# A change to a kernel

A Trainium2 kernel in Tile. Each change is traced through the code before it is run; then its result is given, and at the end why.

## The inputs

From the reference program:

~~~python
D_MODEL = 2048
BATCH = 1
SEQ = 256
DEPTH = 1
CHUNK = 64
N_HEADS_M = 4
HEAD_DIM_M = 256
D_M = N_HEADS_M * HEAD_DIM_M
N_HEADS_SB = 8
HEAD_DIM_SB = 128
D_SB = N_HEADS_SB * HEAD_DIM_SB
CONV_W = 4
D_FF = 5632
D_PLE = 256
Q_BLOCK = 128
ALPHA = (2.0 * DEPTH) ** 0.25
BETA = (8.0 * DEPTH) ** -0.25
LN_EPS = 1e-5
NEG_BIG = -1e30
F_BIAS_LO = 3.0
F_BIAS_HI = 6.0
IN_COLS = 4 * D_M + 2 * N_HEADS_M + 3 * D_SB + 2 * D_MODEL
kernel_name = "hybrid_mlstm_stickbreaking_macaron_deepnorm"
_drawn_inputs = setup_inputs
def setup_inputs(seed: int = 0) -> dict:
    key = jax.random.key(seed)
    ks = jax.random.split(key, 24)
    f32 = jnp.float32
    def nrm(k, shape, scale):
        return jax.random.normal(k, shape, f32) * scale
    col_scale = jnp.concatenate([
        jnp.ones((2 * D_M,), f32), jnp.full((D_M,), BETA, f32),
        jnp.ones((D_M + 2 * N_HEADS_M + 2 * D_SB,), f32), jnp.full((D_SB,), BETA, f32),
        jnp.ones((2 * D_MODEL,), f32)])
    f_bias = jnp.linspace(F_BIAS_LO, F_BIAS_HI, N_HEADS_M, dtype=f32)
    b_gates_m = jnp.concatenate([nrm(ks[5], (DEPTH, N_HEADS_M), 0.1),
                                 f_bias[None, :] + nrm(ks[6], (DEPTH, N_HEADS_M), 0.1)], axis=-1)
    return {
        "x": nrm(ks[0], (BATCH, SEQ, D_MODEL), 1.0),
        "p": nrm(ks[1], (DEPTH, BATCH, SEQ, D_PLE), 1.0),
        "ffn1_w1": nrm(ks[2], (DEPTH, D_MODEL, D_FF), D_MODEL ** -0.5),
        "ffn1_w3": nrm(ks[3], (DEPTH, D_MODEL, D_FF), D_MODEL ** -0.5),
        "ffn1_w2": nrm(ks[4], (DEPTH, D_FF, D_MODEL), BETA * D_FF ** -0.5),
        "ln1_g": 1.0 + nrm(ks[7], (DEPTH, D_MODEL), 0.02),
        "ln1_b": nrm(ks[8], (DEPTH, D_MODEL), 0.02),
        "w_in": nrm(ks[9], (DEPTH, D_MODEL, IN_COLS), D_MODEL ** -0.5) * col_scale,
        "b_gates_m": b_gates_m,
        "conv_m": nrm(ks[10], (DEPTH, CONV_W, 2 * D_M), CONV_W ** -0.5),
        "norm_m": 1.0 + nrm(ks[11], (DEPTH, D_M), 0.02),
        "w_up_m": nrm(ks[12], (DEPTH, D_M, D_MODEL), BETA * D_M ** -0.5),
        "w_up_sb": nrm(ks[13], (DEPTH, D_SB, D_MODEL), BETA * D_SB ** -0.5),
        "w_out": nrm(ks[14], (DEPTH, D_MODEL, D_MODEL), BETA * D_MODEL ** -0.5),
        "ln2_g": 1.0 + nrm(ks[15], (DEPTH, D_MODEL), 0.02),
        "ln2_b": nrm(ks[16], (DEPTH, D_MODEL), 0.02),
        "ffn2_w1": nrm(ks[17], (DEPTH, D_MODEL, D_FF), D_MODEL ** -0.5),
        "ffn2_w3": nrm(ks[18], (DEPTH, D_MODEL, D_FF), D_MODEL ** -0.5),
        "ffn2_w2": nrm(ks[19], (DEPTH, D_FF, D_MODEL), BETA * D_FF ** -0.5),
        "ln3_g": 1.0 + nrm(ks[20], (DEPTH, D_MODEL), 0.02),
        "ln3_b": nrm(ks[21], (DEPTH, D_MODEL), 0.02),
        "w_ple_gate": nrm(ks[22], (DEPTH, D_MODEL, D_MODEL), D_MODEL ** -0.5),
        "w_ple_proj": nrm(ks[23], (DEPTH, D_PLE, D_MODEL), D_PLE ** -0.5),
    }
def setup_inputs(seed=0):
    import zlib
    import numpy as np
    out = dict(_drawn_inputs(seed))
    spreads = {}
    factors = {'ln1_g': 3.088,
     'ln1_b': 2.885,
     'norm_m': 8.0,
     'ln2_g': 3.022,
     'ln2_b': 3.196,
     'ln3_g': 3.201,
     'ln3_b': 3.073}
    for name, (base, spread) in spreads.items():
        noise = np.random.default_rng([zlib.crc32(name.encode()), seed]).standard_normal(out[name].shape)
        drawn = base * np.exp(spread * noise) if base else spread * noise
        out[name] = jnp.asarray(drawn.astype(out[name].dtype))
    for name, factor in factors.items():
        out[name] = (out[name] * factor).astype(out[name].dtype)
    return out
~~~

## The kernel

This version passes the check below. Parts that the changes do not touch are left out, as marked.

~~~python
import heapq
from contextlib import ExitStack
import concourse.bass as bass
import concourse.tile as tile
from concourse import mybir
from concourse._compat import with_exitstack
F32 = mybir.dt.float32
F32R = mybir.dt.float32r
ACT = mybir.ActivationFunctionType
ALU = mybir.AluOpType
P = 128
S = 256
TT = S // P
D = 2048
FF = 5632
HM, DM = 4, 256
HS, DS = 8, 128
PLE = 256
ALPHA = 2.0 ** 0.25
EPS = 1e-5
COL = 512
PAGES = 51
TEMP_BUFS = 6
SEED_AHEAD = 5
HELD = {"ffn": (12, 6), "mix": (6, 6), "woven": (10, 6), "wide": (12, 6)}
RAW_EDGE, SPLIT_EDGE = 4, 11
EDGE = 6
SB_GROUPS = ((8, 9, 2, 3), (10, 11, 4, 5), (12, 13, 6, 7), (14, 15))
AHEAD = 3
PSUM_BUFS = 8
SKEW = 6
HEAD = 2
LAG = 12
TURNED = 30
WARM = 5
WARM2 = 6
TURN_GAP = 3.4
BANK_GAP = 3.0
STICK_GAP = 12.0
GATED_GAP = 16.0
DELAY = {
    "away": 5.0, "sig": 5.0, "form": 10.0, "form_step": 8.0, "ln_turn": 3.6, "ln_step": 2.1, "gb": 14.0, "h": 8.0, "silu": 6.0, "late": 9.0, "last": 5.0, "rest": 0.0, "mt": 3.2,
    "sbt": 4.6, "g0": 3.0, "g1": 4.0, "g2": 12.0, "cv0": 1.0, "cv1": 5.0, "cv2": 1.3,
    "m0": 4.0, "m1": 4.0, "m2": 2.0, "m3": 4.6, "m4": 4.6, "sa": 1.4, "s0": 6.5, "s1a": 4.0, "s1": 4.5, "s2": 3.0, "s3": 5.0, "s4": 5.5,
}
class Sched:
    def __init__(self):
        self.now = 0.0
        self.heap = []
        self.count = 0
        self.slots = []
    def spawn(self, gen, delay=0.0):
        self.count += 1
        heapq.heappush(self.heap, (self.now + delay, self.count, gen))
    def slot(self, delay, gap):
        due = self.now + delay
        for t in sorted(self.slots):
            if abs(t - due) < gap - 1e-9:
                due = t + gap
        self.slots = [t for t in self.slots if t > self.now - gap] + [due]
        return due - self.now
    def spaced(self, gen, delay, gap):
        self.spawn(gen, self.slot(delay, gap))
    def step(self):
        due, _, gen = heapq.heappop(self.heap)
        try:
            delay = next(gen)
        except StopIteration:
            return
        self.count += 1
        heapq.heappush(self.heap, (max(due, self.now) + delay, self.count, gen))
    def run(self):
        while self.heap and self.heap[0][0] <= self.now + 1e-9:
            self.step()
    def until(self, ready):
        while not ready():
            assert self.heap, "nothing left to run"
            self.step()
class ActT:
    def __init__(self, alloc, forms=None, later=False):
        self.alloc, self.soon = alloc, forms is not None and not later
        self.forms, self.whole = forms, {}
        self.tiles = {}
        self.left = {}
    def get(self, c, tt):
        if (c, tt) not in self.tiles:
            self.tiles[c, tt] = self.alloc()
            self.left[c, tt] = 4
        return self.tiles[c, tt]
    def mark(self, c, tt, n):
        self.left[c, tt] -= n
    def ready(self, c, tt):
        return self.left.get((c, tt)) == 0
def columns(name):
    if name != "w_in":
        return None
    sq, gates = 4 * DM * HM + 2 * HM, 4 * DM * HM
    out = [((c, COL),) for c in range(0, gates, COL)] + [((gates, 2 * HM + 2 * DS),)]
    for heads in SB_GROUPS:
        out.append(tuple((sq + h * DS, 2 * DS) for h in heads[::2]))
    return out + [((c, COL),) for c in range(sq + 2 * HS * DS, sq + 3 * HS * DS + 2 * D, COL)]
def laid_out(a, groups):
    import numpy as np
    rows, cols = a.shape
    parts = []
    for ranges in groups or [((c, COL),) for c in range(0, cols, COL)]:
        b = np.concatenate([a[:, c:c + n] for c, n in ranges], axis=1)
        parts.append(b.reshape(rows // (2 * P), 2, P, -1).transpose(0, 2, 1, 3).ravel())
    return np.concatenate(parts)
class Laid:
    def __init__(self, flat, rows, groups, cols=0):
        self.flat, self.at = flat, {}
        at = 0
        for ranges in groups or [((c, COL),) for c in range(0, cols, COL)]:
            n = sum(k for _, k in ranges)
            self.at[ranges] = at, n
            at += rows * n
    def page(self, r, col0, cols):
        at, n = self.at[tuple(col0) if isinstance(col0, list) else ((col0, cols),)]
        assert n == cols and r % (2 * P) == 0
        at += r * n
        return self.flat[at:at + 2 * P * n].rearrange("(p k c) -> p k c", k=2, c=n)
def whole(page):
    return page.rearrange("p k c -> p (k c)")
class Raw:
    def __init__(self, src, cols):
        self.src, self.cols, self.tile, self.early = src, cols, None, False
class Weight:
    def __init__(self, raw, loads, frees, make=None, after=None):
        self.raw, self.loads, self.frees, self.make, self.after = raw, loads, frees, make, after
        self.cols, self.uses, self.index, self.made, self.soon = raw.cols, 0, None, False, []
        self.by_load, self.needs = False, []
class Unit:
    def __init__(self, tile, tt, acc, act, chunk, sub, start, stop, done):
        self.tile, self.cols, self.tt, self.acc = tile, tile.cols, tt, acc
        self.act, self.chunk, self.sub = act, chunk, sub
        self.start, self.stop, self.done, self.onto, self.seed, self.closes = start, stop, done, False, None, True
        tile.uses += 1
class Boundary:
    pass
class Mode:
    def __init__(self, name):
        self.name = name
def weave(main, side):
    n = sum(u.cols for u in main if isinstance(u, Unit))
    out, at, seen = [], 0, 0
    for u in main:
        out.append(u)
        if isinstance(u, Unit):
            seen += u.cols
            while at < len(side) and at * n < seen * len(side):
                out.append(side[at])
                at += 1
    return out
def flat(pairs):
    return [u for p in pairs for u in p]
def skewed(pairs):
    return [p[0] for p in pairs] + [p[1] for p in pairs]
@with_exitstack
def kernel_body(
    ctx: ExitStack,
    tc: tile.TileContext,
    x, ffn1_w1, ffn1_w3, ffn1_w2, ln1_g, ln1_b, w_in, b_gates_m,
    w_up_m, w_up_sb, w_out, ln2_g, ln2_b, ffn2_w1, ffn2_w3, ffn2_w2, ln3_g, ln3_b,
    w_ple_gate, w_ple_proj, x_t, p_t, conv_t, gb1, gb2, gb3, out,
):
    nc = tc.nc
# ... lines 168 to 173 left out
    page_pool = ctx.enter_context(tc.tile_pool(name="page", bufs=PAGES))
    consts = ctx.enter_context(tc.tile_pool(name="consts", bufs=1))
    dram_pool = ctx.enter_context(tc.tile_pool(name="dram", bufs=1, space=bass.MemoryType.DRAM))
    temp_pool = ctx.enter_context(tc.tile_pool(name="temp", bufs=TEMP_BUFS))
    small = ctx.enter_context(tc.tile_pool(name="small", bufs=4))
    ps_pool = ctx.enter_context(tc.tile_pool(name="ps", bufs=PSUM_BUFS, space=bass.MemoryType.PSUM))
# ... lines 180 to 182 left out
    def temp():
        sched.until(lambda: temps[0] < TEMP_BUFS)
        temps[0] += 1
        return temp_pool.tile([P, COL], F32, name="temp", tag="temp")
    def drop(n=1):
        temps[0] -= n
    def bank(delay):
        return sched.slot(delay, BANK_GAP)
    def misc(shape):
        return ps_pool.tile(shape, F32, name="ms", tag="ps")
    def big(shape=(P, 1024)):
        return page_pool.tile(list(shape), F32, name="big", tag="page")
    def act_tile():
        return page_pool.tile([P, 2, 4, P], F32R, name="actT", tag="page")
# ... lines 197 to 199 left out
    def use_table(func):
        if func in tables and tables[func] != table[0]:
            table[0] = tables[func]
            nc.scalar.preload_act_table_set(table[0])
    def activate(out, in_, func, **kw):
        use_table(func)
        nc.scalar.activation(out, in_, func, **kw)
    ones = consts.tile([P, P], F32, name="ones")
    nc.vector.memset(ones[:], 1.0)
    ident = consts.tile([P, P], F32, name="ident")
    nc.gpsimd.affine_select(ident[:], ones[:], pattern=[[-1, P]], compare_op=ALU.is_equal,
                            fill=0.0, base=0, channel_multiplier=1)
    eps = consts.tile([P, 1], F32, name="eps")
    nc.vector.memset(eps[:], EPS)
    res = {}
    def xres(t, c0, n=COL):
        return res[t, c0 // 1024][:, c0 % 1024:c0 % 1024 + n]
    def load_x(c, ts):
        if c not in xT.whole:
            xT.whole[c] = big()
        n = slice(ts.start * COL, ts.stop * COL)
        at = c * P * 2 * COL + ts.start * P * COL
        nc.sync.dma_start(out=xT.whole[c][:, n], in_=x_t[at:at + len(ts) * P * COL].rearrange("(q n) -> q n", q=P))
    rows = {}
    def load_rows():
        for k in range(2):
            for t in range(TT):
                rows[t, k] = big()
                nc.sync.dma_start(out=rows[t, k][:], in_=x[t * P:(t + 1) * P, k * 1024:(k + 1) * 1024])
    away = dram_pool.tile([S, D], F32, name="away")
    def put_away(t, k):
        nc.sync.dma_start(out=away[t * P:(t + 1) * P, k * 1024:(k + 1) * 1024], in_=res.pop((t, k))[:])
        return
        yield
    def bring_back():
        for k in range(2):
            for t in range(TT):
                res[t, k] = big()
                nc.sync.dma_start(out=res[t, k][:], in_=away[t * P:(t + 1) * P, k * 1024:(k + 1) * 1024])
    tri = consts.tile([P, P], F32R, name="tri")
# ... lines 240 to 242 left out
    def make_tri():
        nc.scalar.copy(tri[:], lower)
        drop()
    bound = consts.tile([P, 1 + P], F32, name="bound")
# ... lines 247 to 249 left out
    def split_psum(hi, lo, ps):
        nc.scalar.copy(hi, ps)
        nc.vector.tensor_tensor(out=lo, in0=ps, in1=hi, op=ALU.subtract)
    def turn_four(ps, src):
        for k in range(4):
            nc.tensor.matmul(ps[:, k], src[:, k * P:(k + 1) * P], ident[:], is_transpose=True,
                             start=k == 0, stop=k == 3, skip_group_check=True)
    def transposed(src, act, c, t):
        ps = misc([P, 4, P])
        turn_four(ps, src)
        dst = act.get(c, t)
        whole = src[:, 0:COL].rearrange("q (k s) -> q k s", s=P)
        nc.scalar.copy(whole, ps[:])
        split_psum(dst[:, 0], dst[:, 1], whole)
        act.mark(c, t, 4)
# ... lines 265 to 279 left out
    def forms_later(act, c):
        act.whole[c] = big()
        for t in range(TT):
            hi, lo = (act.tiles[c, t][:, k].rearrange("q k s -> q (k s)") for k in range(2))
            nc.vector.tensor_tensor(out=act.whole[c][:, t * COL:(t + 1) * COL], in0=hi, in1=lo, op=ALU.add)
        yield 4.0
        yield from form_turn(act, c)
    def rows_of(w, r, col0, cols):
        return Raw(w.page(r, col0, cols), cols)
    def plain(raw):
        return Weight(raw, [raw], [raw])
    def group(w, rows, col0, cols, act, done, seed=None):
        accs = [{} for _ in range(TT)]
        pairs = []
        for i, r in enumerate(rows):
            tile = plain(rows_of(w, r, col0, cols))
            pairs.append([Unit(tile, t, accs[t], act, r // COL, r % COL // P,
                               i == 0, i == len(rows) - 1, done) for t in range(TT)])
            for u in pairs[-1]:
                u.onto = seed is not None
                u.seed = seed if i == 0 else None
        return pairs
    def seven(wa, ca, wb, cb, rows, cols, act, done, loaded, classical=()):
# ... lines 303 to 305 left out
        def unit(m, i, tile, src, half, sub):
            onto = m in (2, 4)
            u = Unit(tile, half, accs[m], src, i, sub, i == quads[0] and not onto,
                     i == quads[-1] and not (onto and classical), lambda ps, t, m=m: done(m, ps))
            u.onto, u.closes = onto, m not in ((1, 7, 3, 5) if classical else (1, 7))
            return u
        def plus(out, a, b):
            def make():
                nc.vector.tensor_tensor(out=out.tile[:, :, :cols], in0=a.tile[:, :, :cols], in1=b.tile[:, :, :cols],
                                        op=ALU.add)
            return make
        def plus_load(out, src):
            def make():
                nc.gpsimd.dma_start(out=whole(out.tile[:]), in_=whole(src), accum_op=ALU.add)
            return make
        one, rest, twos, fours, then = [], [], [], [], []
        for i in quads:
# ... lines 323 to 325 left out
            if i in loaded[0]:
                m5 = Weight(b11, [], [], plus_load(b11, b12.src), m1)
                m5.by_load = True
                m1.soon.append(m5)
            else:
                m5 = Weight(b11, [b12], [], plus(b11, b11, b12), m1)
            if i in loaded[1]:
                assert i in loaded[0]
                m7 = Weight(b12, [b12], [b12], plus_load(b12, b22.src), m1)
                m7.by_load = b12.early = True
                (m6 if i != quads[0] else m1).soon.append(m7)
            else:
                m7 = Weight(b12, [b12, b22] if i in loaded[0] else [b22], [b12], plus(b12, b12, b22),
                            m1 if i in loaded[0] else m5)
            m6 = Weight(b11, [b22] if i in loaded[1] else [], [], plus(b11, b11, b22), m5)
            m2 = Weight(b21, [b21], [])
            m4 = Weight(b11, [], [b11, b21], plus(b11, b11, b21), m6)
# ... lines 343 to 348 left out
        for i in range(len(quads) + 1):
            then += twos[i:i + 1] + (fours[i - 1:i] if i else [])
        for w, c, banks in ((wa, ca, (2, 4)), (wb, cb, (3, 5))):
            for i in classical:
# ... lines 353 to 363 left out
    def in_line(pairs):
        out = []
        for head, first, then in pairs:
            at = max(len(out) - 4, 0)
            out = out[:at] + head + out[at:] + first + then
        return out
    def both7(w, ca, cb, act, dest, ready, loaded):
        r, held = {}, {}
        def put(k, t, a, b, op):
            nc.vector.tensor_tensor(out=r[k, t], in0=a, in1=b, op=op)
        def rest():
            z = r[1, 1] = dest(1, 1)
            nc.vector.scalar_tensor_tensor(out=z, in0=held[7], scalar=-1.0, in1=r[1, 0],
                                           op0=ALU.mult, op1=ALU.subtract)
            nc.vector.tensor_tensor(out=held[7], in0=held[7], in1=r[0, 1], op=ALU.add)
            ready(1, 1)
            return
            yield
        def done(m, ps):
            held[m] = ps
            if m == 1:
                r[0, 1] = dest(0, 1)
                nc.scalar.copy(r[0, 1], ps)
            elif m == 2:
                r[0, 0] = dest(0, 0)
                nc.scalar.copy(r[0, 0], ps)
                ready(0, 0)
            elif m == 6:
                r[1, 0] = dest(1, 0)
                put(0, 1, ps, r[0, 1], ALU.add)
                put(1, 0, held[5], r[0, 1], ALU.add)
                sched.spawn(rest(), DELAY["rest"])
            elif m == 4:
                nc.scalar.copy(r[0, 1], ps)
                ready(0, 1)
            elif m == 3:
                sched.until(lambda: (1, 1) in r)
                put(1, 0, ps, r[1, 0], ALU.subtract)
                ready(1, 0)
        return seven(w, ca, w, cb, D, COL, act, done, loaded)
    program = []
    def mode(name):
        program.append(Mode(name))
    def boundary(name):
        program.append(Boundary())
        mode(name)
    class Norm:
        def __init__(self, g, b, gb, act, wait, away=None):
            self.gb_in = gb
            self.g_in, self.b_in, self.act, self.wait, self.away = g, b, act, wait, away
            self.whole, self.scaled = set(), set()
            self.stats, self.half = {}, {}
        def load(self):
            use_table(ACT.Sqrt)
            self.g = [big(), big()]
            self.gb = small.tile([P, 32], F32, name="gbT", tag="gbT", bufs=2)
            nc.sync.dma_start(out=self.gb[:], in_=self.gb_in)
            for k in range(2):
                ks = slice(k * 1024, (k + 1) * 1024)
                nc.sync.dma_start(out=self.g[k][:], in_=self.g_in[ks].partition_broadcast(P))
        def chunk(self, t, c):
            if t not in self.stats:
                self.stats[t] = small.tile([P, 4, 6], F32, name="stats", tag="stats", bufs=2)
            nc.vector.bn_stats(out=self.stats[t][:, c], in_=xres(t, c * COL))
            if c == 3:
                sched.spawn(self.finish(t))
        def finish(self, t):
            mv = small.tile([P, 2], F32, name="mv", tag="mv")
            nc.vector.bn_aggr(out=mv[:], in_=self.stats[t][:])
            rstd = small.tile([P, 1], F32, name="rstd", tag="rstd")
# ... lines 434 to 442 left out
        def turn(self, t, c):
# ... lines 444 to 446 left out
            if act.soon:
                if c not in act.whole:
                    act.whole[c] = big()
                whole = act.whole[c][:, t * COL:(t + 1) * COL]
            else:
                whole = temp()[:]
            whole = whole.rearrange("q (k s) -> q k s", s=P)
# ... lines 454 to 475 left out
                self.whole.update([(t, c), (t, c ^ 1)])
                if self.away:
                    sched.spawn(self.away(t, k), DELAY["away"])
            return
            yield
    def ffn(w1, w3, w2, act, norm, skew=True, ahead=(), before=None):
        fresh = before is None
        n = FF // COL
        hT = ActT(act_tile)
        def turn(src, c, t):
            transposed(src, hT, c, t)
            drop()
            return
            yield
        def up(c):
            s = {}
            def gate(ps, t):
                s[t] = temp()
                activate(s[t][:], ps, ACT.Silu)
            def hidden(ps, t):
                nc.vector.tensor_tensor(out=s[t][:], in0=ps, in1=s[t][:], op=ALU.mult)
                sched.spaced(turn(s[t], c, t), DELAY["h"] + 2.0 * t, TURN_GAP)
            return group(w1, range(0, D, 2 * P), c * COL, COL, act, gate), group(w3, range(0, D, 2 * P), c * COL, COL, act, hidden)
        def up7(c):
            r, held = {}, {}
            def both(out, a, b, op):
                nc.vector.tensor_tensor(out=out, in0=a, in1=b, op=op)
            def done(m, ps):
                held[m] = ps
                if m == 1:
                    r["u"] = temp()
                    nc.scalar.copy(r["u"][:], ps)
                elif m == 2:
                    r["g0"] = temp()
                    activate(r["g0"][:], ps, ACT.Silu)
                elif m == 6:
                    u, v, z = r["u"], temp(), temp()
                    both(u[:], ps, u[:], ALU.add)
                    both(v[:], held[5], u[:], ALU.add)
                    r["v"], r["z"] = v, z
                    sched.spawn(rest(), DELAY["rest"])
                elif m == 4:
                    activate(r["u"][:], ps, ACT.Silu)
                    sched.spawn(late(r["u"], r["v"], r["z"], r["g0"]), DELAY["late" if c < n - 1 else "last"])
                elif m == 3:
                    sched.until(lambda: "rest" in r)
                    both(r["v"][:], ps, r["v"][:], ALU.subtract)
            def rest():
                both(r["z"][:], held[7], r["v"][:], ALU.add)
                both(held[7], held[7], r["u"][:], ALU.add)
                r["rest"] = True
                return
                yield
            def late(u, v, z, g0):
                both(v[:], v[:], g0[:], ALU.mult)
                nc.vector.scalar_tensor_tensor(out=z[:], in0=z[:], scalar=-1.0, in1=u[:], op0=ALU.mult, op1=ALU.mult)
                drop(2)
                sched.spaced(turn(v, c, 0), DELAY["h"], TURN_GAP)
                sched.spaced(turn(z, c, 1), DELAY["h"] + 2.0, TURN_GAP)
                return
                yield
            return seven(w1, c * COL, w3, c * COL, D, COL, act, done, (range(c == 1, 4), range(1, 4)))
        def up74(c, classical):
            r, held = {}, {}
            def both(out, a, b, op):
                nc.vector.tensor_tensor(out=out, in0=a, in1=b, op=op)
            def done(m, ps):
                held[m] = ps
                if m == 1:
                    r["u"] = temp()
                    nc.scalar.copy(r["u"][:], ps)
                elif m == 6:
                    r["v"] = temp()
                    both(r["u"][:], ps, r["u"][:], ALU.add)
                    both(r["v"][:], held[5], r["u"][:], ALU.add)
                    nc.vector.scalar_tensor_tensor(out=held[5], in0=held[7], scalar=-1.0, in1=r["v"][:],
                                                   op0=ALU.mult, op1=ALU.subtract)
                    both(held[7], held[7], r["u"][:], ALU.add)
                    drop()
                elif m == 3:
                    both(ps, ps, r["v"][:], ALU.subtract)
                    drop()
                elif m in (-2, -4):
                    r[m] = temp()
                    activate(r[m][:], ps, ACT.Silu)
                elif m in (-3, -5):
                    x = r[m + 1]
                    both(x[:], ps, x[:], ALU.mult)
                    sched.spaced(turn(x, c, int(m == -5)), DELAY["h"] + 2.0 * (m == -5), TURN_GAP)
            return seven(w1, c * COL, w3, c * COL, D, COL, act, done, (range(1, 4), range(1, 4)), classical)
        def down(*chunks):
            pairs = []
            for g in range(D // COL):
                def put(ps, t, g=g):
                    if fresh and 0 in chunks:
                        if (t, g // 2) not in res:
                            res[t, g // 2] = big()
                        nc.scalar.copy(xres(t, g * COL), ps)
                    elif fresh and n - 2 in chunks:
                        nc.vector.scalar_tensor_tensor(out=xres(t, g * COL), in0=rows[t, g // 2][:, g % 2 * COL:(g % 2 + 1) * COL],
                                                       scalar=2.0 * ALPHA, in1=ps, op0=ALU.mult, op1=ALU.add)
                    elif n - 1 in chunks:
                        activate(xres(t, g * COL), ps, ACT.Copy, scale=0.5)
                        norm.chunk(t, g)
                    else:
                        nc.scalar.copy(xres(t, g * COL), ps)
                def seed(ps, t, g=g):
                    if 0 in chunks:
                        assert (t, g) in before.whole
                        activate(ps, xres(t, g * COL), ACT.Copy, scale=2.0 * ALPHA)
                    else:
                        nc.scalar.copy(ps, xres(t, g * COL))
                pairs += group(w2, [c * COL + r for c in chunks for r in (0, 2 * P)], g * COL, COL, hT, put,
                               None if fresh and 0 in chunks else seed)
            return pairs
        gate, hidden = up(0)
        program.extend((skewed(gate[:SKEW]) if skew else flat(gate[:SKEW])) + flat(gate[SKEW:]))
        side = in_line([up74(1, (2, 3))] + [up7(c) for c in range(2, n)])
        program.extend(flat(hidden)[:HEAD])
        program.extend(weave(flat(hidden)[HEAD:], side[:24]) + side[24:TURNED])
        main, side = flat(down(0)), side[TURNED:]
        for c in range(1, n - 2, 2):
            at = 56 + (LAG - TURNED) * (c == 1)
            program.extend(weave(main, side[:at]))
            main, side = flat(down(c, c + 1)), side[at:]
        program.extend(weave(main, side))
        if fresh:
            program.append(load_rows)
        program.append(norm.load)
        program.extend(ahead)
        tail = down(9) + down(10)
        program.extend(flat(tail[:-SKEW]) + skewed(tail[-SKEW:]))
        boundary("mix")
    xT = ActT(act_tile, ActT(act_tile))
    def start(c, t):
        dst = xT.get(c, t)
        split_psum(dst[:, 0], dst[:, 1],
                   xT.whole[c][:, t * COL:(t + 1) * COL].rearrange("q (k s) -> q k s", s=P))
        xT.mark(c, t, 4)
        if t == TT - 1:
            sched.spawn(form_turn(xT, c), DELAY["form"] + DELAY["form_step"] * c)
        return
        yield
    x1T = ActT(act_tile, ActT(act_tile), True)
    norm1 = Norm(ln1_g[0], ln1_b[0], gb1, x1T, (24.0, 3.0), put_away)
    ffn(*ffn1, xT, norm1, skew=False, ahead=[lambda: mixer_setup()])
    st = {}
    flags = set()
    def mixer_setup():
        st["sel"] = big()[0:HM, 0:HM * P].rearrange("q (h s) -> q h s", s=P)
        nc.vector.memset(st["sel"], 1.0)
        nc.gpsimd.affine_select(st["sel"], st["sel"], pattern=[[-1, HM], [0, P]], compare_op=ALU.is_equal,
                                fill=0.0, base=0, channel_multiplier=1)
        st["cw"] = small.tile([P, 72], F32, name="cw", bufs=1)
        nc.sync.dma_start(out=st["cw"][:], in_=conv_t)
        st["bi"] = small.tile([HM, 1], F32, name="bi", bufs=1)
        st["bf"] = small.tile([HM, 1], F32, name="bf", bufs=1)
        bg = b_gates_m[0].rearrange("(a h) -> a h", h=HM)
        nc.sync.dma_start(out=st["bi"][:], in_=bg[0].rearrange("(h o) -> h o", o=1))
        nc.sync.dma_start(out=st["bf"][:], in_=bg[1].rearrange("(h o) -> h o", o=1))
    def wait(*names):
        while not all(f in flags for f in names):
            yield 0.6
    sq0 = 2 * DM * HM + 2 * DM * HM + 2 * HM
    def sb_columns(ps, t, heads):
        n = len(heads) * DS
        stage = temp()
        nc.scalar.copy(stage[:, :n], ps[:, :n])
        sched.spaced(sb_turn(t, stage, heads), DELAY["sbt"], BANK_GAP)
    def sv_dest(k, t):
        if ("sv", t) not in st:
            st["sv", t] = big()
        return st["sv", t][:, k * COL:(k + 1) * COL]
    def sv_ready(k, t):
        flags.update(("sv", t, 4 * k + h) for h in range(4))
    def sb_turn(t, stage, heads):
        ps = misc([P, 4, P])
        for k in range(len(heads)):
            nc.tensor.transpose(ps[:, k], stage[:, k * P:(k + 1) * P], ident[:])
        for k in range(0, len(heads), 2):
            name, h = ("sq", "sk")[heads[k] // 8], heads[k] % 8
            if (name, "T", h // 4) not in st:
                st[name, "T", h // 4] = big().rearrange("q (h s) -> q h s", s=S)
            nc.scalar.copy(st[name, "T", h // 4][:, h % 4:h % 4 + 2, t * P:(t + 1) * P], ps[:, k:k + 2])
            flags.update([(name, t, h), (name, t, h + 1)])
        drop()
        return
        yield
    stage_g = {}
    def gates_done(ps, t):
        stage_g[t] = small.tile([P, 2 * HM], F32, name="gst", tag="gst", bufs=2)
        nc.scalar.copy(stage_g[t][:], ps[:, 0:2 * HM])
        sb_columns(ps[:, 2 * HM:], t, (0, 1))
        if t == TT - 1:
            sched.spawn(gates(), DELAY["g0"])
    def gates():
        ps = misc([HM, 2, S])
        for k in range(2):
            for t in range(TT):
                nc.tensor.transpose(ps[:, k, t * P:(t + 1) * P], stage_g[t][:, k * HM:(k + 1) * HM], ident[:])
        rows = big()
        ig, zf, sp, zero = (rows[0:HM, k * S:(k + 1) * S] for k in range(4))
        nc.vector.memset(zero, 0.0)
        nc.vector.tensor_scalar(out=ig, in0=ps[:, 0], scalar1=st["bi"][:, 0:1], scalar2=None, op0=ALU.add)
        nc.vector.tensor_scalar(out=zf, in0=ps[:, 1], scalar1=st["bf"][:, 0:1], scalar2=None, op0=ALU.add)
        yield DELAY["g0"]
        activate(sp, zf, ACT.Abs)
        activate(sp, sp, ACT.Exp, scale=-1.0)
        activate(sp, sp, ACT.Ln, bias=ones[0:HM, 0:1])
        yield DELAY["g1"]
        nc.vector.scalar_tensor_tensor(out=zf, in0=zf, scalar=0.0, in1=sp, op0=ALU.min, op1=ALU.subtract)
        nc.vector.tensor_tensor_scan(out=sp, data0=ones[0:HM, 0:1].broadcast_to([HM, S]), data1=zf,
                                     initial=0.0, op0=ALU.mult, op1=ALU.add)
        nc.vector.tensor_tensor(out=ig, in0=ig, in1=sp, op=ALU.subtract)
        nc.vector.tensor_tensor_scan(out=zf, data0=zero, data1=ig,
                                     initial=-3.0e38, op0=ALU.add, op1=ALU.max)
        nc.vector.tensor_tensor(out=sp, in0=sp, in1=zf, op=ALU.add)
        st["M"] = zf
        yield DELAY["g2"]
        ps = misc([P, 2, TT, HM])
        for k, src in enumerate((ig, sp)):
            for t in range(TT):
                nc.tensor.transpose(ps[:, k, t], src[:, t * P:(t + 1) * P], ident[0:HM, 0:HM])
        st["a"] = small.tile([P, TT, HM], F32, name="aT", bufs=1)
        st["em"] = small.tile([P, TT, HM], F32, name="em", bufs=1)
        nc.vector.tensor_copy(out=st["a"][:], in_=ps[:, 0])
        yield DELAY["g0"]
        activate(st["em"][:], ps[:, 1], ACT.Exp, scale=-1.0)
        flags.add("gates")
    def qk_done(which, g):
        stage = {}
        def done(ps, t):
            stage[t] = temp()
            nc.scalar.copy(stage[t][:], ps)
            if t == TT - 1:
                sched.spawn(conv(which, g, stage), DELAY["cv0"])
        return done
    def conv(which, g, stage):
        for e in range(2):
            h = 2 * g + e
# ... lines 716 to 720 left out
            if ("qk", h) not in st:
                st["qk", h] = page_pool.tile([P, 2, 2, S], F32, name="qk", tag="page")
            acc = temp().rearrange("q (k s) -> q k s", s=S)
            def w(j, k):
                b = j * 16 + 8 * which + 2 * h + k
                return st["cw"][:, b:b + 1]
# ... lines 727 to 739 left out
    def v_done(g):
        def done(ps, t):
            st["v", t, g] = big()[:, 0:2 * (DM + 1)].rearrange("q (h d) -> q h d", d=DM + 1)
            nc.scalar.copy(st["v", t, g][:, :, DM:], ones[:, 0:2].rearrange("q (h d) -> q h d", d=1))
            nc.scalar.copy(st["v", t, g][:, :, 0:DM], ps.rearrange("q (h d) -> q h d", d=DM))
            flags.add(("v", t, g))
        return done
    def mo_dest(k, t):
        if ("mo", t) not in st:
            st["mo", t] = big()
        return st["mo", t][:, k * COL:(k + 1) * COL]
    def sigmoids(parts):
        for a, flag in parts:
            activate(a, a, ACT.Sigmoid)
            flags.add(flag)
        return
        yield
    def in_two(tile, flag):
        have = []
        def ready(k, t):
            have.append((tile(t)[:, k * COL:(k + 1) * COL], flag(k, t)))
            if len(have) % 2 == 0:
                sched.spawn(sigmoids(have[-2:]), DELAY["sig"])
        return ready
    mo_ready = in_two(lambda t: st["mo", t], lambda k, t: ("mo", t, k))
    ymT, ysbT = ActT(act_tile), ActT(act_tile)
    def diag(tl):
        return tl[:, 0:512].rearrange("q (a s) -> q a s", s=S)[:, :, 0:P]
    def causal(tl, strict):
        b = bound[:, 1 - strict:1 - strict + P].rearrange("q (a s) -> q a s", a=1).broadcast_to([P, 2, P])
        nc.vector.tensor_tensor(out=diag(tl), in0=diag(tl), in1=b, op=ALU.min)
    ym_away = dram_pool.tile([2 * TT * P, 2 * 4 * P], F32, name="ymaway")
    def ym_rows(c, t):
        r = (c * TT + t) * P
        return ym_away[r:r + P, :].rearrange("p (k a q) -> p k a q", k=2, a=4)
    def put_ym_away(c, t):
        nc.sync.dma_start(out=ym_rows(c, t), in_=ymT.tiles.pop((c, t))[:].bitcast(F32))
        return
        yield
    def bring_ym_back(units):
        def one(c, t):
            ymT.tiles[c, t] = act_tile()
            nc.sync.dma_start(out=ymT.tiles[c, t][:].bitcast(F32), in_=ym_rows(c, t))
        out = []
        for i in range(0, len(units), 4):
            out += [lambda i=i: one(i // 8, i // 4 % 2)] + units[i:i + 4] if i < 16 else units[i:i + 4]
        return out
    def mlstm(h):
# ... lines 788 to 806 left out
        mv = small.tile([P, TT, 2], F32, name="hmv", tag="hmv")
        r = small.tile([P, TT], F32, name="hr", tag="hr")
        den = small.tile([P, TT], F32, name="den", tag="den", bufs=2)
# ... lines 810 to 812 left out
        for t in range(TT):
# ... lines 814 to 818 left out
            nc.scalar.copy(den[:, t:t + 1], ps[:, DM:])
            yield DELAY["m2"] if t else bank(DELAY["m2"])
        nc.vector.tensor_scalar(out=r[:], in0=den[:], scalar1=-1.0, scalar2=None, op0=ALU.mult)
        nc.vector.tensor_tensor(out=r[:], in0=den[:], in1=r[:], op=ALU.max)
# ... lines 823 to 829 left out
        for t in range(TT):
            stats = small.tile([P, 6], F32, name="hst", tag="hst")
            nc.vector.bn_stats(out=stats[:], in_=hs[:, t])
            nc.vector.bn_aggr(out=mv[:, t], in_=stats[:])
        rstd = small.tile([P, TT, 1], F32, name="hrs", tag="hrs")
# ... lines 835 to 878 left out
        n = slice(0, 3 * P)
        activate(z[:, n], ps[:], ACT.Copy, scale=DS ** -0.5)
        activate(sp[:, n], ps[:], ACT.Abs, scale=DS ** -0.5)
        yield DELAY["sa"]
        activate(sp[:, n], sp[:, n], ACT.Exp, scale=-1.0)
        activate(sp[:, n], sp[:, n], ACT.Ln, bias=ones[:, 0:1])
        yield DELAY["s0"]
        nc.vector.scalar_tensor_tensor(out=sp[:, n], in0=z[:, n], scalar=0.0, in1=sp[:, n], op0=ALU.max, op1=ALU.add)
        causal(sp, 1)
        yield DELAY["s1a"]
        halves = act_tile()
        hi, lo = (halves[:, k].rearrange("q a s -> q (a s)") for k in range(2))
        nc.scalar.copy(hi[:, n], sp[:, n])
        nc.vector.tensor_tensor(out=lo[:, n], in0=sp[:, n], in1=hi[:, n], op=ALU.subtract)
        yield bank(DELAY["s1"])
        ps = misc([P, 3 * P])
        nc.tensor.matmul(ps[:], tri[:], hi[:, n], start=True, stop=False)
        nc.tensor.matmul(ps[:], tri[:], lo[:, n], start=False, stop=False)
        nc.tensor.matmul(ps[:, P:2 * P], ones[:], sp[:, 2 * P:3 * P], start=False, stop=True)
        nc.vector.tensor_tensor(out=z[:, n], in0=z[:, n], in1=ps[:], op=ALU.subtract)
        drop()
        yield DELAY["s2"]
        activate(z[:, n], z[:, n], ACT.Exp)
        yield DELAY["s3"]
        causal(z, 1)
        yield bank(DELAY["s4"])
        ps = misc([P, S])
        for s in range(2):
            nc.tensor.matmul(ps[:, P * s:], st["sv", s][:, h * DS:(h + 1) * DS], z[:, 256 * s:256 + P * s],
                             start=(s == 0), stop=(s == 1))
        parts = [(ysbT.get(h // 4, t)[:, :, h % 4], ps[:, t * P:(t + 1) * P]) for t in range(TT)]
        for dst, src in parts:
            nc.scalar.copy(dst[:, 0], src)
        for dst, src in parts:
            nc.vector.tensor_tensor(out=dst[:, 1], in0=src, in1=dst[:, 0], op=ALU.subtract)
        for t in range(TT):
            ysbT.mark(h // 4, t, 1)
        drop()
    def in_sequence(gens):
        for g in gens:
            yield from g
    head = group(w_in, range(0, D, 2 * P), 0, COL, x1T, qk_done(0, 0))
    program.extend(skewed(head[:SKEW]) + flat(head[SKEW:]))
    program.extend(flat(group(w_in, range(0, D, 2 * P), 4096, 2 * HM + 2 * DS, x1T, gates_done)))
    for which, g in ((0, 1), (1, 0), (1, 1)):
        program.extend(flat(group(w_in, range(0, D, 2 * P), which * 1024 + g * COL, COL, x1T, qk_done(which, g))))
        if which == 0:
            program.append(lambda: [sched.spawn(forms_later(x1T, c), 4.0 + 12.0 * c) for c in range(4)])
    program.append(lambda: [sched.spawn(in_sequence([mlstm(a), mlstm(a + 1)])) for a in (0, 2)])
    def v(g):
        return flat(group(w_in, range(0, D, 2 * P), 2048 + g * COL, COL, x1T, v_done(g)))
    def sb(*heads):
        col0 = [(sq0 + h * DS, 2 * DS) for h in heads[::2]]
        return flat(group(w_in, range(0, D, 2 * P), col0, len(heads) * DS, x1T,
                          lambda ps, t: sb_columns(ps, t, heads)))
    heads = iter(range(HS))
    def lane():
        for h in heads:
            yield from stick(h)
    mergedT = ActT(act_tile)
    ga0 = sq0 + 3 * HS * DS
    gt = {}
    def gate_done(g, half):
        def done(ps, t):
            if (g, t) not in gt:
                gt[g, t] = big()
            activate(gt[g, t][:, half * COL:(half + 1) * COL], ps, ACT.Sigmoid)
            flags.add(("gate", g, t, half))
        return done
    def merged(g, t):
        return gt[g // 2 * 2, t][:, g % 2 * COL:(g % 2 + 1) * COL]
    def up_done(g, half, last):
        def done(ps, t):
            sched.until(lambda: ("gate", g, t, half) in flags)
            a = gt[g, t][:, half * COL:(half + 1) * COL]
            nc.vector.tensor_tensor(out=a, in0=ps, in1=a, op=ALU.mult)
            if last:
                nc.vector.tensor_tensor(out=merged(g, t), in0=gt[g, t][:, 0:COL], in1=gt[g, t][:, COL:], op=ALU.add)
                if g == 3:
                    sched.spawn(merge_turn(g, t), DELAY["mt"])
        return done
    def merge_turn(g, t):
        transposed(merged(g, t), mergedT, g, t)
        return
        yield
    def branch(g, half):
        return flat(group(w_in, range(0, D, 2 * P), ga0 + half * D + g * COL, COL, x1T, gate_done(g, half)))
    def ups(g, swap=False):
        parts = [flat(group(w_up_m, range(0, HM * DM, 2 * P), g * COL, COL, ymT, up_done(g, 0, swap))),
                 flat(group(w_up_sb, range(0, HS * DS, 2 * P), g * COL, COL, ysbT, up_done(g, 1, not swap)))]
        if swap:
            parts.reverse()
        return parts[0] + parts[1]
    every = (range(4), range(4))
    def gate_dest(g):
        def dest(k, t):
            if (g, t) not in gt:
                gt[g, t] = big()
            return gt[g, t][:, k * COL:(k + 1) * COL]
        return dest
    later = (range(1, 4), range(1, 4))
    def pair(g):
        return both7(w_in, ga0 + g * COL, ga0 + D + g * COL, x1T, gate_dest(g), in_two(lambda t: gt[g, t], lambda k, t: ("gate", g, t, k)), every)
    program.append(lambda: [sched.spawn(lane()) for _ in range(2)])
    program.append(lambda: sched.spawn(in_sequence([gated(h) for h in range(HM)])))
    gate = branch(0, 1)
    main = v(0) + v(1) + sb(*SB_GROUPS[0]) + sb(*SB_GROUPS[1]) + [Mode("wide")] + sb(*SB_GROUPS[2]) + sb(*SB_GROUPS[3]) + [lambda: sched.spawn(lane())] + branch(0, 0) + gate[:4] + bring_ym_back(gate[4:] + ups(0)) + ups(1) + ups(2)
    mode("woven")
    program.extend(weave(main, in_line([both7(w_in, sq0 + 2 * HS * DS, sq0 + 2 * HS * DS + COL, x1T, sv_dest, sv_ready, later),
                                   both7(w_in, 3072, 3072 + COL, x1T, mo_dest, mo_ready, every), pair(1), pair(2), pair(3)])))
    mode("mix")
    program.append(bring_back)
    program.append(lambda: [sched.spawn(merge_turn(g, t), 1.0 + 2.0 * g + t) for g in range(3) for t in range(TT)])
    program.extend(ups(3))
    x2T = ActT(act_tile, ActT(act_tile))
    norm2 = Norm(ln2_g[0], ln2_b[0], gb2, x2T, (46.0, 4.0))
    def out_done(g):
        def done(ps, t):
            assert (t, g) in norm1.whole
            xs = xres(t, g * COL)
            nc.vector.scalar_tensor_tensor(out=xs, in0=xs, scalar=ALPHA, in1=ps, op0=ALU.mult, op1=ALU.add)
            norm2.chunk(t, g)
        return done
    for g in range(4):
        pairs = group(w_out, range(0, D, 2 * P), g * COL, COL, mergedT, out_done(g))
        if g == 3:
            program.extend(flat(pairs[:-SKEW]) + skewed(pairs[-SKEW:]))
        else:
            program.extend(flat(pairs))
        if g == 1:
            program.append(norm2.load)
    boundary("ffn")
    x3T = ActT(act_tile)
    norm3 = Norm(ln3_g[0], ln3_b[0], gb3, x3T, (10.0, 3.0))
    ffn(*ffn2, x2T, norm3, before=norm2)
    pT = ActT(act_tile)
    proj = {}
    def load_p():
        raw = temp()
        nc.sync.dma_start(out=raw[:], in_=p_t)
        for t in range(TT):
            sched.spawn(turn_p(raw.rearrange("q (t k s) -> q t k s", t=TT, s=P), t), 8.0)
    def turn_p(raw, t):
        dst = pT.get(0, t)
        split_psum(dst[:, 0, 0:2], dst[:, 1, 0:2], raw[:, t])
        pT.mark(0, t, 4)
        if t == TT - 1:
            drop()
        return
        yield
    def proj_done(g):
        def done(ps, t):
            if (g // 2, t) not in proj:
                proj[g // 2, t] = big()
            nc.scalar.copy(proj[g // 2, t][:, (g % 2) * COL:(g % 2 + 1) * COL], ps)
        return done
    def ple_done(g, n):
        def done(ps, t):
            sched.until(lambda: (t, g) in norm3.whole)
            ys = [temp()[:, :n] for _ in range(COL // n)]
            for k, y in enumerate(ys):
                activate(y, ps[:, k * n:(k + 1) * n], ACT.Sigmoid)
            for k, y in enumerate(ys):
                c0 = g * COL + k * n
                nc.vector.tensor_tensor(out=y, in0=y, in1=proj[c0 // 1024, t][:, c0 % 1024:c0 % 1024 + n], op=ALU.mult)
                nc.vector.tensor_tensor(out=y, in0=y, in1=xres(t, c0, n), op=ALU.add)
                nc.sync.dma_start(out=out[t * P:(t + 1) * P, c0:c0 + n], in_=y)
                drop()
        return done
    at = len(program) - 24
    program.insert(at, load_p)
    for g in range(4):
        program.extend(flat(group(w_ple_proj, range(0, PLE, 2 * P), g * COL, COL, pT, proj_done(g))))
    for g, n in enumerate((COL, COL, COL, COL // 2)):
        pairs = group(w_ple_gate, range(0, D, 2 * P), g * COL, COL, x3T, ple_done(g, n))
        program.extend(flat(pairs) if n == COL else flat(pairs[:-2]) + skewed(pairs[-2:]))
    def warm(n):
        ps = misc([P, P])
        for _ in range(n):
            nc.tensor.matmul(ps[:], ones[:], ones[:], start=True, stop=True)
    warm(WARM)
    weights, edges, modes = [], [], [(0, "ffn")]
    for u in program:
        if isinstance(u, Boundary):
            edges.append(len(weights))
        elif isinstance(u, Mode):
            modes.append((len(weights), u.name))
        elif isinstance(u, Unit) and u.tile.index is None:
            u.tile.index = len(weights)
            weights.append(u.tile)
    raws = []
    for r in (r for w in weights for r in w.loads):
        raws.insert(len(raws) - (AHEAD if r.early else 0), r)
    splits = {}
    pos = {"load": 0, "split": 0, "at": 0, "raw": 0}
    def at_edge(j):
        return any(-EDGE <= j - e < EDGE for e in edges)
    def limits(j):
        if at_edge(j):
            return RAW_EDGE, SPLIT_EDGE
        return HELD[[m for e, m in modes if e <= j][-1]]
    def pieces(j):
        return [slice(0, 1), slice(1, 2)] if j < 2 else [slice(0, 2)]
    def loads(most=len(raws)):
        while pos["load"] < most and pos["raw"] < (4 if pos["at"] < 6 else limits(pos["split"])[0]):
            j = pos["load"]
            r = raws[j]
            r.tile = page_pool.tile([P, 2, COL], F32, name="raw", tag="page")
            dst, src = r.tile[:, :, :r.cols], r.src
            if r.cols == COL:
                dst, src = whole(dst), whole(src)
            nc.sync.dma_start(out=dst, in_=src)
            pos["load"] += 1
            pos["raw"] += 1
    def make(j):
        if j >= len(weights):
            return
        w = weights[j]
        if w.after is not None and w.after.index >= pos["split"]:
            return
        if w.make and not w.made and not w.by_load and all(r.tile is not None for r in w.loads + w.needs):
            w.make()
            w.made = True
    def split_one():
        j = pos["split"]
        w = weights[j]
        make(j)
        assert w.made or not w.make
        r = w.raw.tile[:, :, :w.cols]
        splits[j] = [page_pool.tile([P, 2, COL], F32R, name="split", tag="page") for _ in range(2)]
        hi, lo = (h[:, :, :w.cols] for h in splits[j])
# ... lines 1110 to 1126 left out
    def splits_due():
        most = pos["at"] + 3 if pos["at"] < 8 else len(weights)
        while pos["split"] < most and len(splits) < limits(pos["split"])[1]:
            split_one()
            if at_edge(pos["split"]):
                break
    for c in range(4):
        if c == 0:
            loads(1)
            for t in range(TT):
                load_x(0, range(t, t + 1))
        else:
            load_x(c, range(TT))
        for t in range(TT):
# ... lines 1141 to 1149 left out
    live = set()
    def open_bank(u):
        u.acc["ps"] = ps_pool.tile([P, COL], F32, name="mm", tag="ps")
        live.add(id(u.acc))
        if u.seed:
            u.seed(u.acc["ps"][:, :u.cols], u.tt)
    def seeds_due(n):
        for u in units[n:n + SEED_AHEAD]:
            if u.seed and "ps" not in u.acc and len(live) < PSUM_BUFS - 1:
                open_bank(u)
# ... lines 1160 to 1194 left out
_INS = ["x", "ffn1_w1", "ffn1_w3", "ffn1_w2", "ln1_g", "ln1_b", "w_in", "b_gates_m",
        "w_up_m", "w_up_sb", "w_out", "ln2_g", "ln2_b", "ffn2_w1", "ffn2_w3", "ffn2_w2", "ln3_g", "ln3_b",
        "w_ple_gate", "w_ple_proj"]
_OUTS = [((1, S, D), "float32")]
def columns_first(x, p, conv_m, norm_m, **rest):
    import numpy as np
    blocks = np.asarray(x).reshape(TT, P, 4, 4, P).transpose(2, 0, 4, 3, 1)
    out = {"x_t": np.concatenate([blocks[0].ravel(), blocks[1:].transpose(0, 2, 1, 3, 4).ravel()]),
           "p_t": np.asarray(p).reshape(TT, P, 2, P).transpose(3, 0, 2, 1).reshape(P, COL),
           "conv_t": np.concatenate([np.asarray(conv_m).reshape(-1, P), np.asarray(norm_m).reshape(-1, P)]).T}
    for n in (1, 2, 3):
        out[f"gb{n}"] = np.concatenate([np.asarray(rest[f"ln{n}_{v}"]).reshape(-1, P) for v in "gb"]).T
    return out
def kernel(**inputs):
# ... lines 1209 to 1213 left out
    for name in _INS:
# ... lines 1215 to 1218 left out
        args.append(nc.dram_tensor(f"in_{name}_dram", a.shape, mybir.dt.from_np(a.dtype), kind="ExternalInput").ap())
    for name, a in columns_first(**inputs).items():
        arrays[f"in_{name}_dram"] = a = np.ascontiguousarray(a)
        args.append(nc.dram_tensor(f"in_{name}_dram", a.shape, mybir.dt.from_np(a.dtype), kind="ExternalInput").ap())
    for i, (shape, dtype) in enumerate(_OUTS):
        dt = mybir.dt.from_np(np.dtype(dtype))
        args.append(nc.dram_tensor(f"out_{i}_dram", shape, dt, kind="ExternalOutput").ap())
# ... lines 1226 to 1230 left out
~~~

## The check

Each version is built for the chip and then run in the instruction-level simulator with its race detector on. The run must end, and the outputs must be finite and agree with the reference within bounds. A version can fail by a data race, a semaphore race, a deadlock, NaN or inf, wrong values, a read of memory that it has not written, or a refusal by the build. The simulator fills memory that was never written with NaN and refuses most reads of bytes that still belong to an earlier tile. Tile gives a tile its slot at its first write; tiles of one tag take their slots in the order in which the code first writes them, while other ready work may be reordered; a deadlock over slots is found when the kernel is built.

## Change 1, to the kernel above

~~~diff
--- before.py
+++ after.py
@@ -22,16 +22,15 @@
 PAGES = 51
 TEMP_BUFS = 6
 SEED_AHEAD = 5
-HELD = {"ffn": (12, 6), "mix": (6, 6), "woven": (10, 6), "wide": (12, 6)}
+HELD = {"early": (14, 8), "ffn": (12, 6), "mix": (6, 6), "woven": (10, 6), "wide": (12, 6)}
 RAW_EDGE, SPLIT_EDGE = 4, 11
 EDGE = 6
 SB_GROUPS = ((8, 9, 2, 3), (10, 11, 4, 5), (12, 13, 6, 7), (14, 15))
 AHEAD = 3
 PSUM_BUFS = 8
 SKEW = 6
-HEAD = 2
 LAG = 12
-TURNED = 30
+TURNED = 12
 WARM = 5
 WARM2 = 6
 TURN_GAP = 3.4
@@ -588,15 +587,17 @@
                 pairs += group(w2, [c * COL + r for c in chunks for r in (0, 2 * P)], g * COL, COL, hT, put,
                                None if fresh and 0 in chunks else seed)
             return pairs
+        mode("early")
         gate, hidden = up(0)
-        program.extend((skewed(gate[:SKEW]) if skew else flat(gate[:SKEW])) + flat(gate[SKEW:]))
+        program.extend((skewed(gate[:SKEW]) if skew else flat(gate[:SKEW])) + flat(gate[SKEW:] + hidden))
         side = in_line([up74(1, (2, 3))] + [up7(c) for c in range(2, n)])
-        program.extend(flat(hidden)[:HEAD])
-        program.extend(weave(flat(hidden)[HEAD:], side[:24]) + side[24:TURNED])
+        program.extend(side[:TURNED])
         main, side = flat(down(0)), side[TURNED:]
         for c in range(1, n - 2, 2):
             at = 56 + (LAG - TURNED) * (c == 1)
             program.extend(weave(main, side[:at]))
+            if c == 1:
+                mode("ffn")
             main, side = flat(down(c, c + 1)), side[at:]
         program.extend(weave(main, side))
         if fresh:
@@ -991,7 +992,7 @@
     program.append(lambda: [sched.spawn(merge_turn(g, t), 1.0 + 2.0 * g + t) for g in range(3) for t in range(TT)])
     program.extend(ups(3))
     x2T = ActT(act_tile, ActT(act_tile))
-    norm2 = Norm(ln2_g[0], ln2_b[0], gb2, x2T, (46.0, 4.0))
+    norm2 = Norm(ln2_g[0], ln2_b[0], gb2, x2T, (12.0, 3.0))
     def out_done(g):
         def done(ps, t):
             assert (t, g) in norm1.whole
~~~

### Trace

1. The hunks, in order.
 - `HELD` gains `"early": (14, 8)`: 14 raw pages and 8 split pairs of tag `page`, against (12, 6).
 - `HEAD` goes and `TURNED` falls from 30 to 12: order of units only.
 - `ffn` gets `mode("early")` before `up(0)`, places `hidden` whole after `gate`, then `side[:TURNED]`, then `down(0)` woven with the next side units, then `mode("ffn")`. This touches the order of `ps` banks, `temp` slots and pages.
 - `norm2` waits (12.0, 3.0) rather than (46.0, 4.0): earlier work on `xres`, earlier last use of its `g` pages.

2. Names. `mode` is defined before `class Norm` and `ffn`, and appends `Mode(name)`. `HEAD` has printed users only on removed lines, `flat(hidden)[:HEAD]` and `flat(hidden)[HEAD:]`; a use in the lines left out cannot be checked. `limits` takes `HELD[[m for e, m in modes if e <= j][-1]]`. At j = 0, `modes` holds (0, "ffn") and then (0, "early"), so the last, "early", wins. In the second ffn, `boundary("ffn")` and `mode("early")` land at one index and "early" wins again. No lookup misses a key.

3. Are units lost or doubled? With `TURNED` = 12, c = 1 gives `at = 56 + (12 - 12) * 1 = 56`, so side units 0..11 run and then 12..67: 68 in all. Before, 30 + (56 - 18) = 68. `weave(main, side[:at])` places every side unit: at the last main unit `seen == n`, and the test runs until `at == len(side)`. `main, side = flat(down(c, c + 1)), side[at:]` continues as before from unit 68. `hidden` is emitted once, whole. Units and their sums are unchanged.

4. Can `down(0)` come before `hT` chunk 0 exists? Its units read `hT`, written by `turn(s[t], c, t)`, spawned at `DELAY["h"] + 2.0 * t` = 8 and 10 after `hidden` closes. Twelve side units lie between. `ActT.ready` supplies a test that a unit can wait on, but the consuming loop is among the lines left out. The old order likewise closed `hidden` inside the first 24-unit weave and left six more side units before `down(0)`. The gap is 12 whole units now, so it has not shrunk below that tail. `down(1, 2)` starts after side unit 67 in both versions, so chunks 1 and 2 have the same lead in side units.

5. Does the seed of `down(0)` in the second ffn meet `assert (t, g) in before.whole` too early? Units before it: gate 8 × 2 = 16, hidden 16, side 12, total 44; with `SEED_AHEAD = 5` the first seed may open near unit 39. Formerly there were 16 + 16 + 30 = 62 units, the first seed near 57. A page of 256 rows split hi/lo plausibly needs several 512-column matmuls; the Trainium skill gives about 216 ns for an isolated warm one, so six take about 1.3 µs. That estimate gives 39 units about 50 µs. A wait of 12 with steps of 3 over eight chunks would end near 33, against 46 + 28 = 74 formerly. The exact formula is in `finish` and `turn`, left out. The wait falls by 34 at the base while the lead falls by 18 units, about 23 µs, so by this estimate the margin grows.

6. Could the shorter wait scale `xres` before the transposes read the unscaled rows? That would give wrong values. `DELAY["ln_turn"]` is 3.6 and `ln_step` 2.1; the deciding lines sit in `finish` and `turn`. The printed part shows separate `scaled` and `whole` sets, but not how they guard. The same class runs with (10.0, 3.0) for `norm3`, an earlier start than 12, and `norm1` at (24.0, 3.0) also feeds forms. The `act.soon` branch differs in where `whole` is kept: `act.whole[c]` rather than `temp()`. No printed line makes the order depend on 46. The point remains open in part.

7. Pages. Each split pair is two 4 KiB pages, so the ceiling becomes 14 + 16 = 30 against 24. During `down(0)` of the first ffn there are 8 `xT` tiles, 4 `res` pages, 2 `hT` tiles for chunk 0 and 2 for chunk 1, plus the forms, whose number is in `form_turn` and unseen. Without forms: 30 + 16 = 46. With eight form tiles the sum is 54, over 51 if both ceilings are reached together. Under the old mode in steady state the same reckoning gives 24 + 8 + 8 + 4 + 8 `hT` = 52, also above 51.

8. Is such an excess a deadlock? The excess consists of prefetch. A raw or split tile waiting for a slot is for a later unit, and earlier splits, already placed, are read by matmuls that free them. `splits_due` and `loads` stop by count, and `mode("ffn")` restores (12, 6) before `down(1, 2)`, when `hT` reaches eight tiles. An `hT` tile queued behind a waiting split gets its turn when older splits drain. A cycle would need the oldest unit to lack its split, and splits are allocated in unit order. Release lines in the driver are left out, so this is the chief remaining doubt. In the second ffn the two `norm2.g` pages end earlier thanks to the shorter wait, which offsets part of the growth.

9. PSUM. `down(0)` now overlaps `up74(1)`, and with it the change from `up74` to `up7(2)`. From `held[7]` and `held[5]` being rewritten in place and m 2 and 4 being `onto`, `up74` appears to keep about five banks at most. The -2 and -4 groups are printed as closing through `activate` into temps. Two `down` banks make seven of 8. `seeds_due` opens more only while `len(live) < PSUM_BUFS - 1`. The lone `misc` tile of `transposed` is written and read in one stretch of code, so it returns promptly. `up7` beside `down` has a like load.

10. Temps. `temp` runs `sched.until(lambda: temps[0] < TEMP_BUFS)`. At the new handover the holders are at most `r[-2]`, `r[-4]` and `u`, `g0`, `v`, `z` of `up7(2)`: six, with pending turns in the heap to drop the first two. `hidden` no longer overlaps most of `up74`, so its two temps add less than before. `assert self.heap` holds while those turns are pending.

11. Accumulation flags: `start` and `stop` belong to each Unit as it is built and move with it. One `acc` gets its own bank from `open_bank`, so the new interleaving puts no second open group into that bank. Hi and lo operands, dtypes and shapes are untouched.

12. Weighing. No certain fault is found. The riskiest new access is the seed's early read of `xres` in `down(0)`, closed by `assert (t, g) in before.whole` together with the wait cut to 12. Next is page pressure in "early", relieved by `mode("ffn")` and by the order of split allocation; a slot deadlock at build would be the likeliest failure. The forecast is a pass.

Verdict before the run: it passes the check (chance of passing: 71 in 100).

### Result

The version deadlocked.

~~~text
DeadlockException: Deadlock detected!
Tile split_13144 (needed by I-13146, InstTensorTensor from kernel.py::1116) is waiting for a slot of tag 'page' of pool 'page' (bufs=51); all of that tag's slots are held by actT_11887, actT_11912, actT_11961, actT_11980, actT_11998, actT_12022, actT_12047, actT_12072, actT_12164, actT_12167, actT_12252, actT_12255, actT_12346, actT_12349, actT_12441, actT_12459, actT_12462, actT_12484, actT_12850, actT_12896, big_11027, big_11029, big_11031, big_11033, raw_12858, raw_12928, raw_12959, raw_12973, raw_12995, raw_13028, raw_13030, raw_13060, raw_13091, raw_13093, raw_13119, raw_13121, raw_13133, [cut]
If the tiles on a line above must be live at the same time, raise bufs= for their tag or give some of them another tag.
  line 1227, in kernel: with tile.TileContext(nc) as tc:
~~~

## Trying a fix

Step 7 counts the excess and step 8 wrongly excuses it. `split_13144` finds all 51 `page` slots taken. Printed before the cut are 20 `actT`, 4 `big` and 13 `raw`. The four `big` fit `bring_back`, hence the second ffn; the 20 `actT` are likely 8 of `x2T`, 8 forms and 4 of `hT`, chunks 0 and 1. That leaves 27 pages, while `"early": (14, 8)` admits 14 + 16 = 30. Chunk 1 is turned after side unit 30, inside the weave of `down(0)`, but `mode("ffn")` stands only behind that weave. Queued splits and raws are freed by matmuls later in the code, likely dependent on work behind the waiting split, so waiting cannot help. A repair must end the deep mode before chunks 1 and 2 join chunk 0. Moving `mode("ffn")` before `down(0)` keeps the deep prefetch over `gate`, `hidden` and twelve side units.

~~~diff
--- before.py
+++ after.py
@@ -593,10 +593,9 @@
         side = in_line([up74(1, (2, 3))] + [up7(c) for c in range(2, n)])
         program.extend(side[:TURNED])
+        mode("ffn")
         main, side = flat(down(0)), side[TURNED:]
         for c in range(1, n - 2, 2):
             at = 56 + (LAG - TURNED) * (c == 1)
             program.extend(weave(main, side[:at]))
-            if c == 1:
-                mode("ffn")
             main, side = flat(down(c, c + 1)), side[at:]
         program.extend(weave(main, side))
~~~

In the weave of `down(0)`, raws and splits take at most 24 pages; with 8 + 8 + 4 and six `hT` tiles that makes 50 of 51. The stretch still in "early" could reach 52 by ceilings, yet its allocations precede `split_13144` and were all served in the failed build. Remaining risks are the drain from (14, 8) to (12, 6), banks of `ps`, and the `norm2` wait cut to 12, whose values this build never tested. A pass is likelier than not. Chance of passing: 76 in 100.

The patched version passed the check.

The pass confirms that ending "early" before `down(0)` cures the fault; no chip ran it. The deeper prefetch over `down(0)` is given up. "A repair must end the deep mode" is too strong: a lower "early" entry in `HELD` is another place. "raws are freed by matmuls" is wrong: `Weight` carries raw pages in `frees`, likely released at a split. The turn "after side unit 30" guesses at left-out lines of `seven`.

## Why change 1 failed

Pages of one tag are given out in code order, so what is live at a point of the code, activations, raws and splits together, has to fit `PAGES = 51` where the releases of the held slots depend on work behind the waiting tile; the message supplies the capacity, `HELD` the limits. Before the change (12, 6) asked for 24 pages for weights there. Some raws keep their pages long: `m2 = Weight(b21, [b21], [])` frees nothing, and `b21` stays until `m4`. The driver lines that release pages are left out, and the message cuts its list, so which later work each holder awaits is inferred.

On a chip. The build stops while the instructions are being ordered, so no program exists and nothing reaches a chip.

The trace in hindsight. Step 7 reached a right warning, 54 against 51. Step 8 went wrong: "The excess consists of prefetch", and "an `hT` tile queued behind a waiting split gets its turn when older splits drain". Draining was assumed, never counted against the releases that stand later in the code. Its sentence "A cycle would need the oldest unit to lack its split" is too narrow: a prefetched tile that waits while the releases of the held slots depend on work behind it is enough, whichever unit it serves.

Step 7 also softened its own finding: the old mode's 52 took eight `hT` tiles, while at the new handover, with four, the same sum is 48, so the change added six. A passing ceiling of 52 did not show that 54 passes.

Step 7 placed the peak in the first ffn; the message likely points to the second, which step 2 had noted. Step 8's early end of the `norm2.g` pages was likely already spent there and was not enough. Step 12 repeated the error when it called the page pressure relieved by `mode("ffn")`, which stood too late, and by the order of split allocation. The patched version keeps the 12.0 wait and the early seeds of step 12's riskiest access, and passes.

To carry over. When a change raises prefetch limits in a pool whose tag also holds activations, add the limits to the live tiles at that point and compare with `bufs`. Before calling an excess harmless prefetch, check which pages are freed only by later units that need slots of the same tag.
